# Two-part evacuation of the transposed hidden activations in the expert loop, with its semaphores

A Trainium2 kernel in raw Bass, reviewed for correctness before it was run.

## The reference

~~~python
import math
import jax, jax.numpy as jnp
from jax import lax
import numpy as np
D_MODEL = 1024
BATCH = 1
SEQ = 2048
DEPTH = 1
D_MIX = D_MODEL
DN_WIDTH = D_MIX // 2
DN_HEADS = 4
DN_HEAD_DIM = DN_WIDTH // DN_HEADS
DN_CONV = 4
DN_CHUNK = 64
CF_WIDTH = D_MIX - DN_WIDTH
CF_KERNEL = 31
IN_COLS = 4 * DN_WIDTH + 2 * DN_HEADS + 2 * CF_WIDTH
N_GROUPS = 8
EXPERTS_PER_GROUP = 8
N_EXPERTS = N_GROUPS * EXPERTS_PER_GROUP
TOP_K = 2
D_EXPERT = D_MODEL // 2
MOE_BLOCK = 128
EPS = 1e-6
N_MOD = 6
kernel_name = "hybrid_deltanet_conformer_hmoe_block"
F32 = jnp.float32
def rms_norm(x, w):
    xf = x.astype(F32)
    y = xf * lax.rsqrt(jnp.mean(xf * xf, axis=-1, keepdims=True) + EPS)
    return (y * w.astype(F32)).astype(x.dtype)
def layer_norm(x, w, b):
    xf = x.astype(F32)
    mu = jnp.mean(xf, axis=-1, keepdims=True)
    xc = xf - mu
    var = jnp.mean(xc * xc, axis=-1, keepdims=True)
    return (xc * lax.rsqrt(var + EPS) * w.astype(F32) + b.astype(F32)).astype(x.dtype)
def l2norm(x):
    return x * lax.rsqrt(jnp.sum(x * x, axis=-1, keepdims=True) + EPS)
def causal_depthwise_conv(x, w):
    K, C = w.shape
    return lax.conv_general_dilated(
        x, w[:, None, :].astype(x.dtype), window_strides=(1,), padding=[(K - 1, 0)],
        dimension_numbers=("NWC", "WIO", "NWC"), feature_group_count=C)
def gated_delta_rule(q, k, v, g, beta):
    B, S, H, dk = q.shape
    dv = v.shape[-1]
    C = DN_CHUNK
    N = S // C
    def chunks(t):
        t = jnp.moveaxis(t, 2, 1)
        return t.reshape((B, H, N, C) + t.shape[3:])
    q, k, v, g, beta = chunks(q), chunks(k), chunks(v), chunks(g), chunks(beta)
    q = q * (dk ** -0.5)
    g = jnp.cumsum(g, axis=-1)
    causal = jnp.tril(jnp.ones((C, C), dtype=bool))
    strict = jnp.tril(jnp.ones((C, C), dtype=bool), -1)
    decay = jnp.exp(jnp.where(causal, g[..., :, None] - g[..., None, :], -jnp.inf))
    k_beta = k * beta[..., None]
    a = jnp.where(strict, jnp.einsum("bhncd,bhnsd->bhncs", k_beta, k) * decay, 0.0)
    rhs = jnp.concatenate([v * beta[..., None], k_beta * jnp.exp(g)[..., None]], axis=-1)
    sol = lax.linalg.triangular_solve(a, rhs, left_side=True, lower=True, unit_diagonal=True)
    u, w = sol[..., :dv], sol[..., dv:]
    attn = jnp.einsum("bhncd,bhnsd->bhncs", q, k) * decay
    q_g = q * jnp.exp(g)[..., None]
    g_last = g[..., -1]
    k_dec = k * jnp.exp(g_last[..., None] - g)[..., None]
    def step(state, inp):
        u_c, w_c, attn_c, qg_c, kd_c, gl_c = inp
        v_new = u_c - jnp.einsum("bhcd,bhde->bhce", w_c, state)
        o = jnp.einsum("bhcd,bhde->bhce", qg_c, state) + jnp.einsum("bhcs,bhse->bhce", attn_c, v_new)
        state = state * jnp.exp(gl_c)[..., None, None] + jnp.einsum("bhcd,bhce->bhde", kd_c, v_new)
        return state, o
    xs = tuple(jnp.moveaxis(t, 2, 0) for t in (u, w, attn, q_g, k_dec, g_last))
    state0 = jnp.zeros((B, H, dk, dv), F32)
    _, o = lax.scan(step, state0, xs)
    o = jnp.moveaxis(o, 0, 2).reshape(B, H, S, dv)
    return jnp.moveaxis(o, 1, 2)
def hybrid_mixer(h, w_in, dn_conv_w, dn_a_log, dn_dt_bias, dn_norm_w,
                 cf_pw1_b, cf_dw_w, cf_dw_b, cf_ln_w, cf_ln_b, w_out):
    B, S, _ = h.shape
    proj = jnp.einsum("bsd,de->bse", h, w_in)
    qkv, z, b_logit, a_logit, cf_in = jnp.split(
        proj, [3 * DN_WIDTH, 4 * DN_WIDTH, 4 * DN_WIDTH + DN_HEADS, 4 * DN_WIDTH + 2 * DN_HEADS], axis=-1)
    qkv = jax.nn.silu(causal_depthwise_conv(qkv, dn_conv_w))
    q, k, v = jnp.split(qkv.astype(F32), 3, axis=-1)
    q = l2norm(q.reshape(B, S, DN_HEADS, DN_HEAD_DIM))
    k = l2norm(k.reshape(B, S, DN_HEADS, DN_HEAD_DIM))
    v = v.reshape(B, S, DN_HEADS, DN_HEAD_DIM)
    beta = jax.nn.sigmoid(b_logit.astype(F32))
    g = -jnp.exp(dn_a_log.astype(F32)) * jax.nn.softplus(a_logit.astype(F32) + dn_dt_bias.astype(F32))
    o = gated_delta_rule(q, k, v, g, beta)
    zg = jax.nn.silu(z.astype(F32).reshape(B, S, DN_HEADS, DN_HEAD_DIM))
    o = (rms_norm(o, dn_norm_w) * zg).reshape(B, S, DN_WIDTH).astype(h.dtype)
    cf = jax.nn.glu(cf_in + cf_pw1_b, axis=-1)
    cf = causal_depthwise_conv(cf, cf_dw_w) + cf_dw_b
    cf = jax.nn.silu(layer_norm(cf, cf_ln_w, cf_ln_b))
    mixed = jnp.concatenate([o, cf.astype(h.dtype)], axis=-1)
    return jnp.einsum("bsd,de->bse", mixed, w_out)
def hierarchical_moe(h, w_router_group, b_router_group, w_router_expert, b_router_expert,
                     w_gate, w_up, w_down):
    B, S, D = h.shape
    T = B * S
    xt = h.reshape(T, D)
    grp_prob = jax.nn.softmax(jnp.dot(xt, w_router_group).astype(F32) + b_router_group.astype(F32), axis=-1)
    grp_p, grp_idx = lax.top_k(grp_prob, 1)
    exp_logits = (jnp.dot(xt, w_router_expert).astype(F32) + b_router_expert.astype(F32))
    exp_logits = exp_logits.reshape(T, N_GROUPS, EXPERTS_PER_GROUP)
    sel = jnp.take_along_axis(exp_logits, grp_idx[:, :, None], axis=1)[:, 0]
    top_p, top_local = lax.top_k(jax.nn.softmax(sel, axis=-1), TOP_K)
    top_p = top_p / jnp.sum(top_p, axis=-1, keepdims=True)
    weights = grp_p * top_p
    expert_id = grp_idx * EXPERTS_PER_GROUP + top_local
    n_assign = T * TOP_K
    flat_e = expert_id.reshape(-1)
    flat_w = weights.reshape(-1)
    flat_tok = jnp.arange(n_assign, dtype=jnp.int32) // TOP_K
    order = jnp.argsort(flat_e)
    sorted_e = flat_e[order]
    counts = jnp.bincount(flat_e, length=N_EXPERTS)
    padded = (counts + MOE_BLOCK - 1) // MOE_BLOCK * MOE_BLOCK
    start = jnp.cumsum(counts) - counts
    pend = jnp.cumsum(padded)
    pstart = pend - padded
    dest = pstart[sorted_e] + jnp.arange(n_assign, dtype=jnp.int32) - start[sorted_e]
    n_blocks = -(-n_assign // MOE_BLOCK) + N_EXPERTS
    rows = n_blocks * MOE_BLOCK
    row_tok = jnp.zeros((rows,), jnp.int32).at[dest].set(flat_tok[order])
    row_w = jnp.zeros((rows,), F32).at[dest].set(flat_w[order])
    block_start = jnp.arange(n_blocks, dtype=jnp.int32) * MOE_BLOCK
    block_e = jnp.minimum(jnp.sum(pend[None, :] <= block_start[:, None], axis=1), N_EXPERTS - 1)
    def run_block(args):
        tok, e = args
        xb = xt[tok]
        hid = jax.nn.silu(jnp.dot(xb, w_gate[e])) * jnp.dot(xb, w_up[e])
        return jnp.dot(hid, w_down[e])
    y = lax.map(run_block, (row_tok.reshape(n_blocks, MOE_BLOCK), block_e))
    y = y.reshape(rows, D) * row_w[:, None].astype(y.dtype)
    out = jnp.zeros((T, D), y.dtype).at[row_tok].add(y)
    return out.reshape(B, S, D)
def setup_inputs(seed: int = 0) -> dict:
    key = jax.random.key(seed)
    ks = jax.random.split(key, 32)
    L, D = DEPTH, D_MODEL
    nrm = lambda k, shape, s: jax.random.normal(k, shape, F32) * s
    gain = lambda k, shape: 1.0 + 0.02 * jax.random.normal(k, shape, F32)
    dt = jnp.exp(jax.random.uniform(ks[7], (L, DN_HEADS), F32) * (math.log(0.1) - math.log(1e-3)) + math.log(1e-3))
    return {
        "x": nrm(ks[0], (BATCH, SEQ, D), 1.0),
        "c": nrm(ks[1], (BATCH, D), 1.0),
        "w_ada": nrm(ks[2], (L, D, N_MOD * D), 0.5 * D ** -0.5),
        "b_ada": nrm(ks[3], (L, N_MOD * D), 0.02),
        "norm_pre_mix": gain(ks[4], (L, D)),
        "norm_post_mix": gain(ks[5], (L, D)),
        "w_in": nrm(ks[6], (L, D, IN_COLS), D ** -0.5),
        "dn_conv_w": nrm(ks[8], (L, DN_CONV, 3 * DN_WIDTH), DN_CONV ** -0.5),
        "dn_a_log": jnp.log(jax.random.uniform(ks[9], (L, DN_HEADS), F32, 1.0, 16.0)),
        "dn_dt_bias": dt + jnp.log(-jnp.expm1(-dt)),
        "dn_norm_w": gain(ks[10], (L, DN_HEAD_DIM)),
        "cf_pw1_b": nrm(ks[11], (L, 2 * CF_WIDTH), 0.02),
        "cf_dw_w": nrm(ks[12], (L, CF_KERNEL, CF_WIDTH), CF_KERNEL ** -0.5),
        "cf_dw_b": nrm(ks[13], (L, CF_WIDTH), 0.02),
        "cf_ln_w": gain(ks[14], (L, CF_WIDTH)),
        "cf_ln_b": nrm(ks[15], (L, CF_WIDTH), 0.02),
        "w_out": nrm(ks[16], (L, D_MIX, D), D_MIX ** -0.5),
        "norm_pre_ffn": gain(ks[17], (L, D)),
        "norm_post_ffn": gain(ks[18], (L, D)),
        "w_router_group": nrm(ks[19], (L, D, N_GROUPS), D ** -0.5),
        "b_router_group": nrm(ks[20], (L, N_GROUPS), 0.01),
        "w_router_expert": nrm(ks[21], (L, D, N_EXPERTS), D ** -0.5),
        "b_router_expert": nrm(ks[22], (L, N_EXPERTS), 0.01),
        "w_gate": nrm(ks[23], (L, N_EXPERTS, D, D_EXPERT), D ** -0.5),
        "w_up": nrm(ks[24], (L, N_EXPERTS, D, D_EXPERT), D ** -0.5),
        "w_down": nrm(ks[25], (L, N_EXPERTS, D_EXPERT, D), D_EXPERT ** -0.5),
    }
def reference(x, c, w_ada, b_ada, norm_pre_mix, norm_post_mix, w_in, dn_conv_w, dn_a_log, dn_dt_bias,
              dn_norm_w, cf_pw1_b, cf_dw_w, cf_dw_b, cf_ln_w, cf_ln_b, w_out, norm_pre_ffn, norm_post_ffn,
              w_router_group, b_router_group, w_router_expert, b_router_expert, w_gate, w_up, w_down):
    c_act = jax.nn.silu(c)
    for l in range(DEPTH):
        mod = jnp.einsum("bd,de->be", c_act, w_ada[l]) + b_ada[l]
        shift1, scale1, gate1, shift2, scale2, gate2 = jnp.split(mod[:, None, :], N_MOD, axis=-1)
        h = rms_norm(x, norm_pre_mix[l]) * (1.0 + scale1) + shift1
        h = hybrid_mixer(h, w_in[l], dn_conv_w[l], dn_a_log[l], dn_dt_bias[l], dn_norm_w[l],
                         cf_pw1_b[l], cf_dw_w[l], cf_dw_b[l], cf_ln_w[l], cf_ln_b[l], w_out[l])
        x = x + gate1 * rms_norm(h, norm_post_mix[l])
        h = rms_norm(x, norm_pre_ffn[l]) * (1.0 + scale2) + shift2
        h = hierarchical_moe(h, w_router_group[l], b_router_group[l], w_router_expert[l], b_router_expert[l],
                             w_gate[l], w_up[l], w_down[l])
        x = x + gate2 * rms_norm(h, norm_post_ffn[l])
    return x
_drawn_inputs = setup_inputs
def setup_inputs(seed=0):
    import zlib
    import numpy as np
    out = dict(_drawn_inputs(seed))
    spreads = {}
    factors = {'cf_ln_b': 2.693, 'norm_post_ffn': 8.0, 'b_router_expert': 2.887}
    for name, (base, spread) in spreads.items():
        noise = np.random.default_rng([zlib.crc32(name.encode()), seed]).standard_normal(out[name].shape)
        drawn = base * np.exp(spread * noise) if base else spread * noise
        out[name] = __import__('jax').numpy.asarray(drawn.astype(out[name].dtype))
    for name, factor in factors.items():
        out[name] = (out[name] * factor).astype(out[name].dtype)
    return out
~~~

## The kernel before

This version passed the check below.

Parts that the change does not touch are left out, as marked.

~~~python
from contextlib import ExitStack
import numpy as np
import concourse.bass as bass
from concourse import mybir
from concourse.alu_op_type import AluOpType as ALU
P = 128
SEQ, D = 2048, 1024
NCH = SEQ // P
KD = D // P
HEADS, HD = 4, 128
DNW = HEADS * HD
CFW = D - DNW
CFG = CFW // P
DNT, CFT = 4, 31
QKVG = 3 * DNW // P
ZH = (DNW + 2 * HEADS) // 2
COL_Z, COL_BA, COL_CFA, COL_CFB = 3 * DNW, 4 * DNW, 4 * DNW + 2 * HEADS, 4 * DNW + 2 * HEADS + CFW
IN_COLS = COL_CFB + CFW
LEVELS = 7
NG, EPG = 8, 8
NE = NG * EPG
NR = NG + NE
DE = 512
KE = DE // P
EPS = 1e-6
ROOT_D = float(D) ** 0.5
HB = P // 2
PAIRS = NE // 2
GROUPS, EACH = 11, 4
FULL = 9
LONG, SHORT = 2 * GROUPS, EACH * GROUPS
POS = LONG + SHORT
SHORTS = [j for j in range(SHORT) if j < EACH * FULL or j % EACH != EACH - 1]
QB = P // 4
STEPS = 2 * SEQ // HB + GROUPS + len(SHORTS) - GROUPS
I_START = POS
I_SHORT = I_START + LONG + 1
I_STEP = I_SHORT + SHORT
I_COLS = I_STEP + STEPS + 1
INV = LEVELS - 2
ADA = 6 * D // 512
ADA_FIRST = 4
PT = 32
RANK_BITS, STEP_BITS, WIDTH_BITS = 11, 7, 2
AT_STEP, AT_WIDTH, AT_ROW = 1 << RANK_BITS, 1 << (RANK_BITS + STEP_BITS), 1 << (RANK_BITS + STEP_BITS + WIDTH_BITS)
FREE_ROW = 1 << 14
SCRATCH = "Internal"
F32, BF16, I32, U32 = mybir.dt.float32, mybir.dt.bfloat16, mybir.dt.int32, mybir.dt.uint32
ACT = mybir.ActivationFunctionType
AXX = mybir.AxisListType.X
CH_C, CH_NPRE, CH_NFFN = 0, KD, 2 * KD
CH_DNW = 3 * KD
CH_CFB = CH_DNW + QKVG * DNT
CH_CFW = CH_CFB + 2 * CFG
CH_DWB = CH_CFW + CFG * CFT
CH_LNW, CH_LNB = CH_DWB + CFG, CH_DWB + 2 * CFG
CH_COLS = CH_DWB + 3 * CFG
C_ID, C_UI, C_US, C_LS, C_ONE, C_LV = 0, 1, 2, 3, 4, 5
C_MATS = 5 + LEVELS
R_ADA, R_NPM, R_NPF = 0, 6 * D, 7 * D
R_DNN = 8 * D
R_ALOG, R_DT, R_RB = R_DNN + HD, R_DNN + HD + HEADS, R_DNN + HD + 2 * HEADS
R_COLS = R_RB + NR
BK = P // 2
BLOCKS = [(h, half) for h in range(HEADS) for half in range(2)]
SWAPPED = {1: (), 2: (2, 3), 3: (1, 3), 4: (2, 3), 5: (1, 3), 6: ()}
# ... lines 67 to 85 left out
def build_mixer(nc, t, dram):
    sems = []
    with ExitStack() as own:
        def sb(name, shape, dt=F32):
            return own.enter_context(nc.sbuf_tensor(name, shape, dt))
        def sem(name):
            sems.append(nc.alloc_semaphore(name))
# ... lines 93 to 110 left out
        KD_, KX = sb("K_diag", [P, HEADS, BK]), sb("K_cross", [P, HEADS, BK])
        AT = [sb("A_level0", [P, HEADS, BK]), sb("A_level1", [P, HEADS, BK])]
        Q, NT = sb("Q", [P, HEADS, BK]), sb("NT", [P, 2, 4 * BK])
        M, S = sb("M", [P, HEADS, P]), sb("S", [P, HEADS, P])
# ... lines 115 to 141 left out
        def ps(name, shape):
            return own.enter_context(nc.psum_tensor(name, shape, F32))
# ... lines 144 to 162 left out
        (ba_biased, ba_neg, ba_exp, ba_ln, beta_den, softplus, g_ready, gU_ready, dec_ps, gates_ps,
         dec_exp, gates_exp, EU_masked, EU_ready) = map(sem, (
            "ba_biased", "ba_neg", "ba_exp", "ba_ln", "beta_den", "softplus", "g_ready", "gU_ready",
            "dec_ps", "gates_ps", "dec_exp", "gates_exp", "EU_masked", "EU_ready"))
        (qkv_act, qk_sq, kr_ps, vr_ps, ssq_ps, ssn_ready, ssk_ready, ssk_eps, k_copied, kdec_ready,
         k_scale, sqk_ready, vs_ready, kk_ps, attn_ps, KT_ready, attnT_ready) = map(sem, (
            "qkv_act", "qk_sq", "k_rows_ps", "v_rows_ps", "ssq_ps", "ssn_ready", "ssk_ready", "ssk_eps",
            "k_copied", "kdec_ready", "k_scale", "sqk_ready", "vs_ready", "kk_ps", "attn_ps", "KT_ready", "attnT_ready"))
        (mask_done, n0_ready, t0_ps, t0_ready, p_ps, q_ready, nt_ps, nt_ready, p6_ps, p6_ready, n6_ps,
         m_ready) = map(sem, (
            "mask_done", "n0_ready", "t0_ps", "t0_ready", "p_ps", "q_ready_", "nt_ps", "nt_ready", "p6_ps",
            "p6_ready", "n6_ps", "m_ready"))
        (kS_ps, eS_ready, x_ready, oS_ps, vn_ps, vn_ready, oa_ps, dS_ps, S_decayed, S_ready, o_step, o_ss, o_rs,
         o_gated, oT_ps, oT_ready) = map(sem, (
            "kS_ps", "eS_ready", "xv_ready", "oS_ps", "vn_ps", "vn_ready", "oa_ps", "dS_ps", "S_decayed", "S_ready",
            "o_step", "o_ss", "o_rs", "o_gated", "oT_ps", "oT_ready"))
        csum_half, csum_ready, vsum_half, vsum_ready = map(sem, (
            "channel_sum_half", "channel_sum", "square_sum_half", "square_sum"))
        (mean_ps, xc_ready, xc_sq, var_ps, lnr_var, lnr_ready, lnd_ready, lnr_ps, cfn_ready, cf_ready) = map(sem, (
            "mean_ps", "xc_ready", "xc_sq", "var_ps", "lnr_var", "lnr_ready", "lnd_ready", "lnr_ps", "cfn_ready",
            "cf_ready"))
        (xr_loaded, mix_ps, mix_ss, mix_var, mix_rstd, mix_normed, x1_ready, x1_ss, x1_var, x1_rstd,
         h2n_ready, x1_out, h2n_out, h2T_ps, h2T_ready, lg_ps, lg_ready, lg_out, o_den, consts_set) = map(sem, (
            "xr_loaded", "mix_ps", "mix_ss", "mix_var", "mix_rstd", "mix_normed", "x1_ready", "x1_ss",
            "x1_var", "x1_rstd", "h2n_ready", "x1_out", "h2n_out", "h2T_ps", "h2T_ready", "lg_ps",
            "lg_ready", "lg_out", "o_den", "consts_set"))
        masks_set, inverse_step = sem("masks_set"), sem("inverse_step")
        params_in, rows_in, g1_in, wr_in, bias_cleared, bias_in, adab_in, adab_ps, adab_set, c_silu, selc_set, decay_exp = map(sem, (
            "params_in", "rows_in", "g1_in", "w_r_in", "bias_cleared", "bias_in", "ada_bias_in", "ada_bias_ps", "ada_bias_set", "c_silu", "tile_rows_set", "decay_exp"))
        wa_in = [sem(f"w_ada_in{n}") for n in range(ADA_FIRST)]
        win_in = [sem(f"w_in_in{n}") for n in range(6)]
        wout_in = [sem("w_out_in0"), sem("w_out_in1")]
        ada_ps, part_read, sum_ps, sum_read, g2_out, params_set = map(sem, (
            "ada_ps", "ada_part_read", "ada_sum_ps", "ada_sum_read", "g2_out", "params_set"))
        ident = t.cst[:, C_ID, :]
# ... lines 198 to 203 left out
        WIN_PARTS = ((COL_CFA, COL_CFA + CFW), (COL_CFB, COL_CFB + CFW), (0, DNW), (DNW, 2 * DNW),
# ... lines 205 to 207 left out
        ITEMS = ((COL_CFA, 1, cfa_ps, v_evac, 0), (COL_CFB, 0, cfb_ps, z_evac, 0),
# ... lines 209 to 266 left out
        def _(pe):
            def ada(n):
# ... lines 269 to 272 left out
                for k in range(KD):
                    col = k % (P // PT) * PT
                    mm = pe.matmul(ada_part[col:col + PT, :], cact[:, k:k + 1].to_broadcast([P, PT]), wa[u][:, k, :],
                                   start=(k < P // PT), stop=(k >= P // PT and not (biased and col == 0)))
                if biased:
                    pe.wait_ge(bias_in, 16)
# ... lines 279 to 303 left out
            def project(j, first, last):
                for g in range(first, last):
                    col, bank, written, reader, same = ITEMS[g // 4]
                    if isinstance(j, int) and j == 0 and g % 4 == 0:
                        pe.wait_ge(win_in[g // 4], 16)
                    if g == 0:
# ... lines 310 to 312 left out
                    for k in range(KD):
                        mm = pe.matmul(pj[bank][:, g % 4, :], t.win[:, k, col + (g % 4) * P:col + (g % 4 + 1) * P],
                                       hT[:, k, :], start=(k == 0), stop=(k == KD - 1))
                    if g % 4 == 3:
                        mm.then_inc(written, 1)
            def project_z(j, part):
                if isinstance(j, int) and j == 0:
                    pe.wait_ge(win_in[5], 16)
                pe.wait_ge((k_evac, v_evac)[part], j + 1)
                for k in range(KD):
                    mm = pe.matmul(pjf[part][:, 0:ZH], hT[:, k, :], t.win[:, k, COL_Z + part * ZH:COL_Z + (part + 1) * ZH],
                                   start=(k == 0), stop=(k == KD - 1))
                if part == 1:
# ... lines 326 to 407 left out
            def level_nt(i, l):
# ... lines 409 to 416 left out
                for h, half in in_turns(l, 1):
                    if l == INV and half == 1:
                        continue
                    bank, slot = placed(l, 1)[h, half]
# ... lines 421 to 458 left out
            def project_out(i, first, last):
# ... lines 460 to 462 left out
                else:
                    pe.wait_ge(oT_ready, i + 1)
                if isinstance(i, int) and i == 0:
                    pe.wait_ge(wout_in[1 if first else 0], 16)
                    pe.wait_ge(sum_read, ADA)
# ... lines 468 to 485 left out
            def ada_turn(i, n):
                if isinstance(i, int) and i == 0:
                    ada_total(n - 1)
                    if n < ADA:
                        ada(n)
            def turn(i, before, front, ahead):
# ... lines 492 to 509 left out
                for l in range(1, INV + 1):
# ... lines 511 to 520 left out
                    if l == 2:
                        ln_spread(i)
                    if before and l == 3:
                        router(i - 1, i + 1)
                last_p(i)
# ... lines 526 to 576 left out
        def _(act):
# ... lines 578 to 581 left out
            def front_hT(j, first=0, last=KD):
                act.wait_ge(xnT_ps, j + 1)
                act.wait_ge(z_ps, j)
                for k in range(first, last):
                    ins = act.activation(hT[:, k, :], pj[1 - k // 4][:, k % 4, :], ACT.Identity, bias=t.B1[:, k:k + 1],
                                         scale=t.A1[:, k:k + 1])
                if last == KD:
# ... lines 589 to 602 left out
            def front_qkv(j, n, written, evac):
# ... lines 604 to 606 left out
                bank = pj[1 - n % 2]
                act.copy(pre[:, 4 * n:4 * n + 4, DNT - 1:], bank[:]).then_inc(evac, 1)
            def front_z(j):
                act.wait_ge(z_ps, j + 1)
# ... lines 611 to 614 left out
                act.activation(znf[:, ZH:DNW], pjf[1][:, 0:DNW - ZH], ACT.Silu)
                act.copy(bar, pjf[1][:, DNW - ZH:ZH]).then_inc(z_evac, 1)
            def front_gates(j):
                act.wait_ge(ba_neg, j + 1)
# ... lines 619 to 637 left out
            def key_squares(i):
                act.wait_ge(kr_ps, i + 1)
                act.wait_ge(dS_ps, i)
                act.copy(krow[:], b5[:]).then_inc(k_copied, 1)
                act.wait_ge(k_copied, i + 1)
                act.wait_ge(ssk_eps, i)
# ... lines 644 to 658 left out
            def first_evac(i):
                act.wait_ge(t0_ps, i + 1)
                act.wait_ge(p6_ps, i)
                act.copy(NT[:, :, 2 * BK:4 * BK], b5[:, 0:2, :]).then_inc(t0_ready, 1)
            def level_evac(i, l):
                act.wait_ge(nt_ps, i * INV + l)
                if l == 1:
                    act.copy(NT[:, :, 0:2 * BK], b56[:, :, 0:2 * BK])
                    act.copy(NT[rows(0), :, 2 * BK:4 * BK], b56[rows(0), 0, 2 * BK:6 * BK].rearrange("p (b c) -> p b c", b=2))
                    ins = act.copy(NT[rows(1), :, 2 * BK:4 * BK],
                                   b56[rows(1), 1, 2 * BK:6 * BK].rearrange("p (b c) -> p b c", b=2))
                elif l < INV:
                    ins = act.copy(NT[:], b56[:, :, 0:4 * BK])
                else:
                    act.wait_ge(vn_ps, i)
                    act.copy(NT[rows(0), :, 2 * BK:4 * BK], b56[rows(0), :, 2 * BK:4 * BK])
                    act.copy(M[rows(0), :, 0:BK].rearrange("p (s b) c -> p b s c", b=2),
                             b56[rows(0), :, 0:2 * BK].rearrange("p b (s c) -> p b s c", s=2))
                    for bank in range(2):
                        ins = act.copy(M[rows(1), 1 - bank::2, BK:P],
                                       b56[rows(1), bank, 0:2 * BK].rearrange("p (s c) -> p s c", s=2))
                ins.then_inc(nt_ready, 1)
# ... lines 681 to 685 left out
            def last_n_evac(i):
                act.wait_ge(n6_ps, i + 1)
                act.copy(M[rows(0), :, BK:P], b6[rows(0), 0:2, :].rearrange("p a (b c) -> p (a b) c", b=2)).then_inc(m_ready, 1)
            def values_evac(i):
                act.wait_ge(vn_ps, i + 1)
                act.copy(xv[:], b7[:]).then_inc(vn_ready, 1)
            def heads(i):
                act.wait_ge(oT_ps, i + 1)
                act.copy(mixT[:, 0:HEADS, :], b7[:]).then_inc(oT_ready, 1)
            def mix_squares(i):
                act.wait_ge(mix_ps, i + 1)
# ... lines 697 to 706 left out
            def ada_evac(n):
                act.wait_ge(ada_ps, n + 1)
                if n > 1:
                    act.wait_ge(sum_ps, n - 1)
                act.copy(pb[n % 2], ada_part).then_inc(part_read, 1)
            def ada_turn(i, n):
                if isinstance(i, int) and i == 0:
                    ada_evac(n)
            def turn(i, before, front, ahead):
# ... lines 716 to 811 left out
        def _(pool):
            def rsqrt_row(src, mid, dst, after, var, done, j):
                pool.wait_ge(after, j + 1)
                pool.tensor_tensor(mid, src, eps_d, ALU.add).then_inc(var, 1)
                pool.wait_ge(var, j + 1)
                pool.tensor_tensor(dst, mid, hp[:, 0:1], ALU.pow).then_inc(done, 1)
            def front_rstd(j):
                pool.wait_ge(xn_ready, j)
# ... lines 820 to 832 left out
            def key_norms(i):
# ... lines 834 to 836 left out
                pool.wait_ge(ssk_eps, i + 1)
                pool.tensor_tensor(rk, ssk1, hp[:, 4:8], ALU.pow).then_inc(k_scale, 1)
            def key_scales(i):
                pool.wait_ge(k_scale, 3 * i + 1)
# ... lines 841 to 878 left out
            def ln_rstd(i):
                pool.wait_ge(lnr_var, i + 1)
                pool.tensor_tensor(lnr[:], lnv[:], hp[:, 0:1], ALU.pow).then_inc(lnr_ready, 1)
                pool.wait_ge(lnr_ready, i + 1)
                pool.wait_ge(lnr_ps, i)
# ... lines 884 to 888 left out
            def head_rstd(i):
# ... lines 890 to 892 left out
                pool.wait_ge(o_den, i + 1)
                pool.tensor_tensor(orr, scr[:], hp[:, 0:4], ALU.pow).then_inc(o_rs, 1)
            pool.memset(hp[:], -0.5)
            pool.memset(eps_d, D * EPS)
            pool.memset(S[:], 0.0)
# ... lines 898 to 944 left out
        def _(dve):
# ... lines 946 to 1102 left out
            def logits(i):
                dve.wait_ge(lg_ps, i + 1)
                dve.wait_ge(lg_out, 16 * i)
                dve.tensor_tensor(lgs[:], m_lg, t.rbias[:], ALU.add).then_inc(lg_ready, 1)
            o2_ready, o_scaled, scale_biased = sem("o2_ready"), sem("o_scaled"), sem("scale_biased")
            def ada_read(n):
                dve.wait_ge(sum_ps, n + 1)
# ... lines 1110 to 1133 left out
            def ada_turn(i, n):
                if isinstance(i, int) and i == 0:
                    ada_read(n)
            def turn(i, before, front, ahead):
# ... lines 1138 to 1144 left out
                scaled_values(i)
                cf_rounds(i, FIRST_LATE if isinstance(i, int) and i == 0 else LATE, CFT)
                ada_turn(i, 7)
                if front:
# ... lines 1149 to 1158 left out
                for l in range(1, INV + 1):
# ... lines 1160 to 1165 left out
                    if l == 3:
                        ln_scale(i)
                    if l == 4 and before:
                        logits(i - 1)
                    if front:
# ... lines 1171 to 1185 left out
            LATE, FIRST_LATE = 27, 20
# ... lines 1187 to 1237 left out
MATS = ("w_gate", "w_up", "w_down")
# ... lines 1239 to 1251 left out
def build_routing(nc, r, t, dram):
    with ExitStack() as own:
        def sb(name, shape, dt=F32):
            return own.enter_context(nc.sbuf_tensor(name, shape, dt))
        def sem(name):
            return t.ctx.enter_context(nc.semaphore(name))
# ... lines 1258 to 1280 left out
        rk = own.enter_context(nc.psum_tensor("rank_ps", [P, NCH * NE], F32))
        ip = own.enter_context(nc.psum_tensor("info_ps", [P, 512], F32))
        cb = own.enter_context(nc.psum_tensor("count_ps", [P, 512], F32))
        tb = own.enter_context(nc.psum_tensor("table_ps", [P, 512], F32))
        cn, ccol, nr, basr = cb[:, 0:NE], cb[0:NE, NE:NE + 1], cb[:, 2 * NE:2 * NE + POS], cb[:, 4 * NE:5 * NE]
        loaded, step, shifted, gexp, need_e2, e2, m_ready, rank_ps, perm_ready, order_ps, diag_ready, base_ps = map(
            sem, ("route_in", "route_step", "group_shifted", "group_exp", "gap_ready", "gap_exp", "choices_ready",
                  "rank_ps", "perm_ready", "order_ps", "diag_ready", "base_ps"))
        where_ready, row_made, step_made, table_ps = map(sem, ("where_ready", "row_made", "step_made", "table_ps"))
        info_ready, ready = sem("info_ready"), sem("route_ready")
        begun_ready, short_ps = sem("begun_ready"), sem("short_ps")
        block = own.enter_context(nc.Block())
        @block.sync
# ... lines 1294 to 1356 left out
        def _(dve):
# ... lines 1358 to 1398 left out
            G = lg[:, :, 0:NG]
            E = lg[:, :, NG:NR].rearrange("p t (g e) -> p t g e", g=NG)
# ... lines 1401 to 1479 left out
            dve.wait_ge(where_ready, 1)
            for n in range(2 * NCH):
                at = slice(n % NCH, n % NCH + 1)
                dve.tensor_scalar(rowoh[:, n, :], rowio[:], rowf[:, n // NCH, at], idf[:, n // NCH, at], ALU.is_equal,
                                  ALU.mult).then_inc(row_made, 1)
            dve.wait_ge(gexp, 1)
            then(dve.tensor_reduce(gs[:], ge[:], AXX, ALU.add))
            dve.wait_ge(e2, 1)
            then(dve.scalar_tensor_tensor(gs[:], ew[:], 1.0, gs[:], ALU.add, ALU.mult))
            then(dve.reciprocal(r.wts[:, :, 0], gs[:]))
            then(dve.tensor_tensor(r.wts[:, :, 1], r.wts[:, :, 0], ew[:], ALU.mult))
            dve.wait_ge(info_ready, 4)
            dve.wait_ge(table_ps, 1)
            then(dve.tensor_scalar(free[:], tb[:, 0:STEPS + 2], 0.0, float(FREE_ROW + 1), ALU.is_equal, ALU.mult))
            then(dve.scalar_tensor_tensor(r.ids[:].bitcast(I32), tb[:, 0:STEPS + 2], -1.0, free[:], ALU.add, ALU.add))
            dve.tensor_scalar(r.tok[:].bitcast(I32), r.ids[:].bitcast(I32), 1, None,
                              ALU.logical_shift_right).then_inc(ready, 1)
            dve.wait_ge(ready, 1)
def build_experts_and_combine(nc, r, t, dram):
    with ExitStack() as own:
        def sb(name, shape, dt=F32):
            return own.enter_context(nc.sbuf_tensor(name, shape, dt))
        def sem(name):
            return t.ctx.enter_context(nc.semaphore(name))
        xg, xT = r.xg, sb("xT", [P, KD, P])
        hs, hT = sb("hid", [P, DE]), sb("hidT", [P, KE, P])
        y = sb("y", [P, D])
        gcol, scol = r.gcol, sb("scatter_rows", [P, 1], U32)
        gu_ps, x_ps, y_ps = (own.enter_context(nc.psum_tensor(n, [P, 2, DE], F32)) for n in ("gate_up_ps", "xT_ps", "y_ps"))
        gate, up = gu_ps[:, 0, :], gu_ps[:, 1, :]
        xp = [x_ps[:, n, :].rearrange("p (k c) -> p k c", k=4) for n in range(2)]
        hp = own.enter_context(nc.psum_tensor("hidT_ps", [P, KE, P], F32))
        yp = [y_ps[:, n, :] for n in range(2)]
        moe_ps = [gu_ps, x_ps, y_ps]
        cleared, gcol_set, x_in = r.cleared, r.gcol_set, r.x_in
        (scol_set, y_out, xT_ps, xT_ready, gate_done, up_done, silu_done, hid_ready,
         hidT_done, hidT_ready, y0_done, y1_done, y0_ready, y1_ready) = map(sem, (
            "scatter_rows_set", "y_out", "xT_done", "xT_ready", "gate_done",
            "up_done", "silu_done", "hid_ready", "hidT_done", "hidT_ready", "y0_done", "y1_done", "y0_ready",
            "y1_ready"))
        y_done, y_ready = (y0_done, y1_done), (y0_ready, y1_ready)
        G2, hp2 = sb("G2", [P, D]), sb("half_pow2", [P, 2])
        css, cvar, crs = (sb(n, [P, NCH]) for n in ("css", "cvar", "crs"))
        diags = [[ap[:, n:n + P] for n in range(k, k + 2 * P, P)] for ap in (hs[:], hT[:].rearrange("p k c -> p (k c)"))
                 for k in (0, 2 * P)]
        junk2 = xT[:].rearrange("p k c -> p (k c)")
        spare = [r.longgu[1][:], r.longdn[1][:], r.shortgu[:, 1], r.shortdn[:, 1], r.shortgu[:, 0]]
        yy = [flat[:, n:n + 2 * D].rearrange("p (k d) -> p k d", k=2)
              for flat in (ap.rearrange("p k f -> p (k f)") for ap in spare) for n in range(0, flat.shape[1], 2 * D)]
        npf = yy[-1][:, 0, :]
        x1_homes = [ap.rearrange("p k f -> p (k f)").rearrange("p (n d) -> p n d", d=D)
                    for ap in (r.longgu[0][:], r.longdn[0][:], r.shortdn[:, 0])]
        x1 = [home[:, n, :] for home in x1_homes for n in range(home.shape[1])]
        g2_in, g2_scaled, hp_set, x1_in, diag_set, moe, ss_done, var_done, rs_done, scaled, added, stored = map(sem, (
            "g2_in", "g2_scaled", "half_pow_set", "x1_in", "diag_set", "moe_ready", "c_ss", "c_var", "c_rstd",
            "c_scaled", "c_added", "c_stored"))
        y_in = [sem(f"cy_in{n}") for n in range(NCH)]
        yd = dram["y"].rearrange("(n p k) d -> n p k d", p=P, k=2)
        x1d = dram["x1"].rearrange("(n p) d -> p n d", p=P)
        od = dram["out"].rearrange("o (n p) d -> (o n) p d", p=P)
        ident = t.cst[:, C_ID, :]
        SIDES = ((slice(0, QB), (slice(QB, HB), slice(HB, HB + QB), slice(HB + QB, P))), (slice(0, HB), (slice(HB, P),)))
        def start_of(eng, a):
            return eng.value_load(r.info[0:1, bass.ds(a + I_START, 1)], min_val=0, max_val=STEPS)
        def end_of(eng, a):
            return eng.value_load(r.info[0:1, bass.ds(a + (I_START + 1), 1)], min_val=1, max_val=STEPS)
        def steps_of(eng):
            return eng.value_load(r.info[0:1, I_START + LONG:I_START + LONG + 1], min_val=LONG, max_val=STEPS)
        block = own.enter_context(nc.Block())
        @block.sync
        def _(sp):
            freed = (gate_done, up_done, y1_done)
            def short_behind(n, following, behind, v):
                end = sp.value_load(r.info[0:1, bass.ds(following + I_SHORT, 1)], min_val=1, max_val=STEPS)
                short = short_expert(sp, r, behind)
# ... lines 1555 to 1567 left out
            def load_x1(n, first):
                sp.dma_start(x1_homes[n], x1d[:, first:first + x1_homes[n].shape[1], :]).then_inc(x1_in, 16)
            sp.wait_ge(y1_done, end_of(sp, LONG - 2))
            load_x1(0, 0)
            load_x1(1, KD)
            sp.wait_ge(y1_done, sp.value_load(r.info[0:1, I_SHORT + SHORTS[-1]:I_SHORT + SHORTS[-1] + 1], min_val=1, max_val=STEPS))
            load_x1(2, KD + KE)
            sp.dma_start(G2[:], dram["g2"].to_broadcast([P, D])).then_inc(g2_in, 16)
            sp.dma_start(npf, dram["rows"][:, R_NPF:R_NPF + D].to_broadcast([P, D])).then_inc(g2_in, 16)
# ... lines 1577 to 1588 left out
        def _(pool):
# ... lines 1590 to 1599 left out
            def scatter(s):
                pool.wait_ge(y_out, 16 * s)
                pool.tensor_copy(scol[:], r.ids[:, bass.ds(s, 1)]).then_inc(scol_set, 1)
                pool.wait_ge(scol_set, s + 1)
                pool.wait_ge(y0_ready, s + 1)
                pool.wait_ge(y1_ready, s + 1)
                pool.wait_ge(cleared, 1)
                pool.indirect_dma_start(out=dram["y"], out_offset=bass.IndirectOffsetOnAxis(ap=scol[:], axis=0),
# ... lines 1608 to 1612 left out
                scatter(s)
            pool.memset(hp2[:, 0:1], -0.5)
            pool.memset(hp2[:, 1:2], D * EPS).then_inc(hp_set, 1)
            pool.wait_ge(x_in, 16 * (steps + 2))
            pool.wait_ge(y_out, 16 * steps)
            pool.wait_ge(hp_set, 1)
            for n in range(NCH):
                c = slice(n, n + 1)
                pool.wait_ge(ss_done, n + 1)
                pool.tensor_tensor(cvar[:, c], css[:, c], hp2[:, 1:2], ALU.add).then_inc(var_done, 1)
                pool.wait_ge(var_done, n + 1)
                pool.tensor_tensor(crs[:, c], cvar[:, c], hp2[:, 0:1], ALU.pow).then_inc(rs_done, 1)
        @block.tensor
        def _(pe):
            def x_transposes(s, half):
                if half == 0:
                    pe.wait_ge(x_in, 16 * (s + 1))
                    pe.wait_ge(xT_ready, s)
                xv = xg[:].rearrange("p (q k) -> p k q", k=KD)
                for k in range(4 * half, 4 * half + 4):
                    mm = pe.transpose(xp[half][:, k % 4, :], xv[:, k, :], ident)
                mm.then_inc(xT_ps, 1)
            def gate_up(s, u, v, m):
                out, before, done = ((gate, silu_done, gate_done), (up, hid_ready, up_done))[m]
                if m == 0:
                    pe.wait_ge(xT_ready, s + 1)
                pe.wait_ge(before, s)
                short_side, long_sides = SIDES[u]
                for k in range(KD):
                    for side in long_sides:
                        pe.matmul(out[side, :], xT[:, k, side], r.longgu[u][:, m * KD + k, :], start=(k == 0), stop=(k == KD - 1))
                    w = r.shortgu[:, bass.ds(v, 1), m * KD + k, :].rearrange("p o f -> p (o f)")
                    mm = pe.matmul(out[short_side, :], xT[:, k, short_side], w, start=(k == 0), stop=(k == KD - 1))
                mm.then_inc(done, 1)
            def hid_transposes(s):
                pe.wait_ge(hid_ready, s + 1)
                pe.wait_ge(hidT_ready, s)
                hv = hs[:].rearrange("p (q k) -> p k q", k=KE)
                for k in range(KE):
                    mm = pe.transpose(hp[:, k, :], hv[:, k, :], ident)
                mm.then_inc(hidT_done, 1)
            def down(s, u, v, half):
                pe.wait_ge(hidT_ready, s + 1)
                pe.wait_ge(y_ready[half], s)
                cols = slice(half * 512, (half + 1) * 512)
                short_side, long_sides = SIDES[u]
                for k in range(KE):
                    for side in long_sides:
                        pe.matmul(yp[half][side, :], hT[:, k, side], r.longdn[u][:, k, cols], start=(k == 0), stop=(k == KE - 1))
                    w = r.shortdn[:, bass.ds(v, 1), k, cols].rearrange("p o f -> p (o f)")
                    mm = pe.matmul(yp[half][short_side, :], hT[:, k, short_side], w, start=(k == 0), stop=(k == KE - 1))
                mm.then_inc(y_done[half], 1)
            x_transposes(0, 0)
            x_transposes(0, 1)
            def landed(m, i, u, j):
                pe.wait_ge(r.long_in[m][u], 16 * (i + 1))
                pe.wait_ge(r.short_in[m], 16 * (j + 1))
            with pe.Fori(0, LONG // 2) as i:
                for u in range(2):
                    first, end = start_of(pe, 2 * i + u), end_of(pe, 2 * i + u)
                    with pe.Fori(first, end) as s:
                        j = pe.value_load(r.info[0:1, bass.ds(s + I_STEP, 1)], min_val=0, max_val=len(SHORTS) - 1)
                        v = j % 2
                        landed(0, i, u, j)
                        gate_up(s, u, v, 0)
                        landed(1, i, u, j)
                        gate_up(s, u, v, 1)
                        x_transposes(s + 1, 0)
                        hid_transposes(s)
                        x_transposes(s + 1, 1)
                        landed(2, i, u, j)
                        down(s, u, v, 0)
                        down(s, u, v, 1)
            pe.wait_ge(xT_ready, steps_of(pe) + 1)
            for n in range(NCH):
                pe.wait_ge(diag_set, 2 * (n + 1))
                pe.wait_ge(y_in[n], 16)
                if n > 2:
                    pe.wait_ge(scaled, n - 2)
                for half in range(2):
                    for k in range(2):
                        mm = pe.matmul(moe_ps[n % 3][:, half, :], diags[n % 4][k], yy[n][:, k, half * 512:(half + 1) * 512],
                                       start=(k == 0), stop=(k == 1))
                mm.then_inc(moe, 1)
        @block.scalar
        def _(act):
            def x_evac(s):
                act.wait_ge(xT_ps, 2 * (s + 1))
                act.wait_ge(up_done, s)
                for k in range(KD):
                    ins = act.activation(xT[:, k, :], xp[k // 4][:, k % 4, :], ACT.Identity,
                                         bias=t.B2[:, k:k + 1], scale=t.A2[:, k:k + 1])
                ins.then_inc(xT_ready, 1)
            def silu(s):
                act.wait_ge(gate_done, s + 1)
                act.wait_ge(hidT_done, s)
                act.activation(hs[:], gate, ACT.Silu).then_inc(silu_done, 1)
            def hid_evac(s):
                act.wait_ge(hidT_done, s + 1)
                act.wait_ge(y1_done, s)
                act.copy(hT[:], hp[:]).then_inc(hidT_ready, 1)
            def steps_of_expert(i, u):
                with act.Fori(start_of(act, 2 * i + u), end_of(act, 2 * i + u)) as s:
                    silu(s)
                    hid_evac(s)
                    x_evac(s + 1)
            def long_behind(i, u):
                end, long = end_of(act, 2 * i + u), long_expert(act, r, 2 * i + u + 2)
                act.wait_ge(gate_done, end)
                load_long(act, r, dram, 0, long, u)
                act.wait_ge(up_done, end)
                load_long(act, r, dram, 1, long, u)
                act.wait_ge(y1_done, end)
                load_long(act, r, dram, 2, long, u)
            x_evac(0)
            with act.Fori(0, LONG // 2 - 1) as i:
                for u in range(2):
                    steps_of_expert(i, u)
                    long_behind(i, u)
            for u in range(2):
                steps_of_expert(LONG // 2 - 1, u)
            for u in range(2):
                for m in range(3):
                    act.wait_ge(r.long_in[m][u], 16 * (LONG // 2))
            def weigh(n):
                for k in range(2):
                    act.activation(diags[n % 4][k], ident, ACT.Identity, scale=r.wts[:, n, k:k + 1]).then_inc(diag_set, 1)
            act.wait_ge(y1_done, steps_of(act))
            for n in range(4):
                weigh(n)
            for n in range(NCH):
                act.wait_ge(moe, n + 1)
                if n > 0:
                    act.wait_ge(ss_done, n)
                act.activation(junk2, moe_ps[n % 3][:].rearrange("p k c -> p (k c)"), ACT.Square,
                               accum_out=css[:, n:n + 1]).then_inc(ss_done, 1)
                if n + 4 < NCH:
                    weigh(n + 4)
        @block.vector
        def _(dve):
            steps = steps_of(dve)
            with dve.Fori(0, steps) as s:
                dve.wait_ge(up_done, s + 1)
                dve.wait_ge(silu_done, s + 1)
                dve.tensor_tensor(hs[:], hs[:], up, ALU.mult).then_inc(hid_ready, 1)
                for half in range(2):
                    dve.wait_ge(y_done[half], s + 1)
# ... lines 1760 to 1778 left out
def build(nc, dram):
    with ExitStack() as ctx:
        def sb(where, name, shape, dt=F32):
            return where.enter_context(nc.sbuf_tensor(name, shape, dt))
# ... lines 1783 to 1800 left out
        r.long_in = [[ctx.enter_context(nc.semaphore(f"long_{n}{u}")) for u in range(2)] for n in ("gate", "up", "down")]
        r.short_in = [ctx.enter_context(nc.semaphore(f"short_{n}")) for n in ("gate", "up", "down")]
        r.cleared, r.gcol_set, r.x_in = (ctx.enter_context(nc.semaphore(n)) for n in ("xg_cleared", "gather_rows_set", "x_in"))
        with ExitStack() as wts:
            r.xg, r.gcol = sb(wts, "xg", [P, D]), sb(wts, "gather_rows", [P, 1], U32)
            r.longgu, r.longdn = [sb(wts, "longgu0", [P, 2 * KD, DE])], [sb(wts, "longdn0", [P, KE, D])]
            r.shortgu, r.shortdn = sb(wts, "shortgu", [P, 2, 2 * KD, DE]), sb(wts, "shortdn", [P, 2, KE, D])
            build_routing(nc, r, t, dram)
            r.longgu.append(sb(wts, "longgu1", [P, 2 * KD, DE]))
            r.longdn.append(sb(wts, "longdn1", [P, KE, D]))
            build_experts_and_combine(nc, r, t, dram)
def _constants():
# ... lines 1813 to 1825 left out
def kernel(**inputs):
# ... lines 1827 to 1847 left out
    for n, v in feeds.items():
        v = np.ascontiguousarray(v)
        arrays[f"in_{n}_dram"] = v
        dram[n] = nc.dram_tensor(f"in_{n}_dram", v.shape, mybir.dt.from_np(v.dtype), kind="ExternalInput").ap()
    for n, shape, dt in (("x1", (SEQ, D), F32), ("h2", (SEQ, D), F32), ("y", (2 * SEQ, D), F32),
                         ("lg", (NCH, P, NR), F32), ("g2", (1, D), F32), ("table", (P * (STEPS + 2), 1), U32)):
        dram[n] = nc.dram_tensor(f"{n}_dram", shape, dt, kind=SCRATCH).ap()
    dram["out"] = nc.dram_tensor("out_0_dram", (1, SEQ, D), F32, kind="ExternalOutput").ap()
# ... lines 1856 to 1859 left out
~~~

## The change

The expert loop transposes each step's hidden activations on the tensor engine, copies them to SBUF on the scalar engine, and feeds them to the down projection. The change splits that copy into two halves so the scalar engine can start after the first two transposes. The down projection can then start on its first two contraction tiles while the other two are still being copied. Two new semaphores, `hidT_half` and `hidT_late`, carry the finer hand-off, and the aim is a shorter gap on the tensor engine between `hid_transposes` and `down`.

~~~diff
--- before.py
+++ after.py
@@ -1512,11 +1512,11 @@
         yp = [y_ps[:, n, :] for n in range(2)]
         moe_ps = [gu_ps, x_ps, y_ps]
         cleared, gcol_set, x_in = r.cleared, r.gcol_set, r.x_in
         (scol_set, y_out, xT_ps, xT_ready, gate_done, up_done, silu_done, hid_ready,
-         hidT_done, hidT_ready, y0_done, y1_done, y0_ready, y1_ready) = map(sem, (
+         hidT_half, hidT_done, hidT_ready, hidT_late, y0_done, y1_done, y0_ready, y1_ready) = map(sem, (
             "scatter_rows_set", "y_out", "xT_done", "xT_ready", "gate_done",
-            "up_done", "silu_done", "hid_ready", "hidT_done", "hidT_ready", "y0_done", "y1_done", "y0_ready",
+            "up_done", "silu_done", "hid_ready", "hidT_half", "hidT_done", "hidT_ready", "hidT_late", "y0_done", "y1_done", "y0_ready",
             "y1_ready"))
         y_done, y_ready = (y0_done, y1_done), (y0_ready, y1_ready)
         G2, hp2 = sb("G2", [P, D]), sb("half_pow2", [P, 2])
         css, cvar, crs = (sb(n, [P, NCH]) for n in ("css", "cvar", "crs"))
@@ -1645,19 +1645,23 @@
                     mm = pe.matmul(out[short_side, :], xT[:, k, short_side], w, start=(k == 0), stop=(k == KD - 1))
                 mm.then_inc(done, 1)
             def hid_transposes(s):
                 pe.wait_ge(hid_ready, s + 1)
-                pe.wait_ge(hidT_ready, s)
+                pe.wait_ge(hidT_late, s)
                 hv = hs[:].rearrange("p (q k) -> p k q", k=KE)
                 for k in range(KE):
                     mm = pe.transpose(hp[:, k, :], hv[:, k, :], ident)
+                    if k == KE // 2 - 1:
+                        mm.then_inc(hidT_half, 1)
                 mm.then_inc(hidT_done, 1)
             def down(s, u, v, half):
                 pe.wait_ge(hidT_ready, s + 1)
                 pe.wait_ge(y_ready[half], s)
                 cols = slice(half * 512, (half + 1) * 512)
                 short_side, long_sides = SIDES[u]
                 for k in range(KE):
+                    if half == 0 and k == KE // 2:
+                        pe.wait_ge(hidT_late, s + 1)
                     for side in long_sides:
                         pe.matmul(yp[half][side, :], hT[:, k, side], r.longdn[u][:, k, cols], start=(k == 0), stop=(k == KE - 1))
                     w = r.shortdn[:, bass.ds(v, 1), k, cols].rearrange("p o f -> p (o f)")
                     mm = pe.matmul(yp[half][short_side, :], hT[:, k, short_side], w, start=(k == 0), stop=(k == KE - 1))
@@ -1707,11 +1711,13 @@
                 act.wait_ge(gate_done, s + 1)
                 act.wait_ge(hidT_done, s)
                 act.activation(hs[:], gate, ACT.Silu).then_inc(silu_done, 1)
             def hid_evac(s):
+                act.wait_ge(hidT_half, s + 1)
+                act.wait_ge(y1_done, s)
+                act.copy(hT[:, 0:KE // 2, :], hp[:, 0:KE // 2, :]).then_inc(hidT_ready, 1)
                 act.wait_ge(hidT_done, s + 1)
-                act.wait_ge(y1_done, s)
-                act.copy(hT[:], hp[:]).then_inc(hidT_ready, 1)
+                act.copy(hT[:, KE // 2:, :], hp[:, KE // 2:, :]).then_inc(hidT_late, 1)
             def steps_of_expert(i, u):
                 with act.Fori(start_of(act, 2 * i + u), end_of(act, 2 * i + u)) as s:
                     silu(s)
                     hid_evac(s)
~~~

## The check

The check is the build for the chip, then a run in the instruction-level simulator with its race detector on. The run must end, and the outputs must be finite and agree with the reference within bounds. The ways it can end:

A. it passes
B. a data race: two accesses to the same memory (SBUF, PSUM or DRAM) that nothing orders, a PSUM bank conflict among them
C. a semaphore race: a wait that different increments can meet, or an increment or clear that is not ordered with a wait and can change what the wait sees
D. deadlock or hang: instructions wait on each other for ever, whether the build finds the cycle, the simulator stops, or the run times out
E. NaN or inf turns up in an output or on the way
F. wrong values: finite, but they differ from the reference by more than the check allows
G. a read of memory that was never written or still holds another tile's data, or an access out of bounds
H. the build refuses the kernel: no space, an operand or instruction that the hardware rules do not allow, or a check of the builder such as low-precision accumulation
I. the chip stops the program with an error

## The review, before the run

**PSUM tensor `hp`, the riskiest place.** `hp` is `nc.psum_tensor("hidT_ps", [P, KE, P], F32)` with `KE = 4`. That is 4 × 128 × 4 B = 2048 B per partition, exactly one bank. The halves `hp[:, 0:2, :]` and `hp[:, 2:4, :]` are therefore the two 1 KiB ends of the same bank, on the same 128 partitions.

In the old version the scalar engine read `hp` only after `act.wait_ge(hidT_done, s + 1)`, which the last transpose raises. The next step's transposes waited for `hidT_ready`. Writer and reader were never in the bank together.

In the new version the order within step `s` is:
- PE writes `hp[:, 0, :]` and `hp[:, 1, :]`, and the k = 1 transpose raises `hidT_half` to s + 1.
- PE goes straight on to `hp[:, 2, :]` and `hp[:, 3, :]`. No wait stands between k = 1 and k = 2.
- ACT passes `act.wait_ge(hidT_half, s + 1)`. Its other wait, `y1_done >= s`, belongs to the previous step's `down`, which precedes these transposes in PE order, so it holds nothing back.
- ACT runs `act.copy(hT[:, 0:KE // 2, :], hp[:, 0:KE // 2, :])`. Its wait on `hidT_done` comes only after this copy.

Nothing orders the first copy against transposes k = 2 and k = 3. The bytes are disjoint, but the bank and all four quadrants are shared. The Trainium skill's page "PSUM — Partial Sum Buffer" says a TensorE write and a ScalarE read in the same bank and quadrant collide even at disjoint columns. It advises guarding by bank and quadrant, not by address. The overlap is also likely in time, because two transposes remain when the copy is released. It arises from step 0 onward.

The neighbouring buffers respect banks. `gate` and `up` take one bank each, `xp[0]` and `xp[1]` one each, and `yp[0]` and `yp[1]` one each with separate ready semaphores. Only this hand-off splits a bank.

**SBUF `hT`.** The first copy waits on `y1_done >= s`, so the previous step's reads are over, and the second copy follows on the same engine. `down(s, …, 0)` reads k = 0, 1 after `hidT_ready >= s + 1`, and k = 2, 3 after `hidT_late >= s + 1`. `down` with half = 1 follows on PE and inherits that wait. Safe.

**Next step's `hp` writes.** `pe.wait_ge(hidT_late, s)` covers the previous step's second copy. The first copy came earlier on the same in-order engine. Safe.

**`hs`.** `silu(s)` still waits on `hidT_done >= s`, which stays on the last transpose. Safe.

**Counts.** `hidT_half`, `hidT_done`, `hidT_ready` and `hidT_late` each rise by one per step from a single engine. Every wait is s or s + 1. The two name lists in the `map(sem, …)` unpacking both grew from 14 to 16 in the same order. No wait can be met by a foreign increment.

**Deadlock.** PE needs `hidT_late >= s` from ACT's previous step. ACT needs `hidT_half` and `hidT_done` of the current step, which PE raises without waiting on ACT in between. There is no cycle, and step 0 waits on zero.

**Tail.** `weigh` reuses `hs` and `hT` only after `y1_done` reaches the step total. That follows the last `down`, which itself waited on `hidT_late`. Safe.

**Numerics and layout.** The slices of `hT` and `hp` match, dtypes are unchanged, and each half is fully written before it is read. Each transpose may clear the bank's written-bits, but not the data. No NaN or wrong value follows in a simulator without collision effects.

**Build.** Two more semaphores are needed. The mixer's list of semaphores is not fully shown, so the limit on semaphores is a small open risk. The slices are legal operands.

The least trusted place is the first `act.copy` in `hid_evac` against transposes k = 2 and 3. The way out would be to put the two halves of `hidT_ps` in separate banks.

Chances: A 17%, B 75%, C 1%, D 2%, E 1%, F 1%, G 1%, H 1%, I 1%.

Forecast: B

## The result

The version failed with a data race.

~~~text
PsumBankConflict: PSUM bank conflict (core 0): Activation READ(hidT_ps) and the earlier PE WRITE(hidT_ps) both use PSUM bank 6, partitions 0-31, and nothing orders them: the earlier instruction is PE instruction #6643 and engine Activation is only synchronized with PE instructions through #6641. Two engines may not access one 2048-byte PSUM bank within the same 32-partition quadrant at the same time, reads included and whether or not their bytes overlap (here partitions 0-127 on PE and 0-127 on Activation): the bank is one single-ported RAM per partition and the hardware does not arbitrate. On trn2 the NEFF runs to completion and NRT reports TRAINIUM_NC_ERROR_TYPE_PSUM_COLLISION (NRT_EXEC_COMPLETED_WITH_ERR, code 1004), a colliding read can return corrupted data and a colliding Activation or DVE write is mostly dropped; measured for every pairing of a PE write, an Activation read or write and a DVE read or write in one block, clean across quadrants and across banks. Order the two with a semaphore wait, or put them on different banks. (neuron-cc's scheduler fences such pairs, in a pass concourse does not run; Tile serializes the accesses to each PSUM bank.)
Prior Instruction I-6037 :  PE Matmult out=[dt.float32@hidT_ps_set+384:[[512, 128], [1, 128]]] in=[dt.float32@cst_set:[[1536, 128], [1, 128]], dt.float32@hid_set+3:[[512, 128], [4, 128]]] start_tensor_calc=True stop_tensor_calc=True is_transpose=True tile_size=(128, 128) tile_position=(0, 0)  update:S[hidT_done]++1
Current Instruction I-6599 : ACT TensorCopy wait:S[y1_done]>=R[Activation_Activation_steps_of_expert_fori_6587_i_snap_6590] out=[dt.float32@hidT_set:[[512, 128], [1, 256]]] in=[dt.float32@hidT_ps_set:[[512, 128], [1, 256]]]  update:S[hidT_ready]++1
~~~

## The repair

A later version passed the same check. Against the failing version:

~~~diff
--- before.py
+++ after.py
@@ -1502,19 +1502,19 @@
         def sem(name):
             return t.ctx.enter_context(nc.semaphore(name))
         xg, xT = r.xg, sb("xT", [P, KD, P])
         hs, hT = sb("hid", [P, DE]), sb("hidT", [P, KE, P])
         y = sb("y", [P, D])
         gcol, scol = r.gcol, sb("scatter_rows", [P, 1], U32)
         gu_ps, x_ps, y_ps = (own.enter_context(nc.psum_tensor(n, [P, 2, DE], F32)) for n in ("gate_up_ps", "xT_ps", "y_ps"))
         gate, up = gu_ps[:, 0, :], gu_ps[:, 1, :]
         xp = [x_ps[:, n, :].rearrange("p (k c) -> p k c", k=4) for n in range(2)]
-        hp = own.enter_context(nc.psum_tensor("hidT_ps", [P, KE, P], F32))
+        hp = own.enter_context(nc.psum_tensor("hidT_ps", [P, 2, KE, P], F32))
         yp = [y_ps[:, n, :] for n in range(2)]
         moe_ps = [gu_ps, x_ps, y_ps]
         cleared, gcol_set, x_in = r.cleared, r.gcol_set, r.x_in
         (scol_set, y_out, xT_ps, xT_ready, gate_done, up_done, silu_done, hid_ready,
          hidT_half, hidT_done, hidT_ready, hidT_late, y0_done, y1_done, y0_ready, y1_ready) = map(sem, (
             "scatter_rows_set", "y_out", "xT_done", "xT_ready", "gate_done",
             "up_done", "silu_done", "hid_ready", "hidT_half", "hidT_done", "hidT_ready", "hidT_late", "y0_done", "y1_done", "y0_ready",
             "y1_ready"))
         y_done, y_ready = (y0_done, y1_done), (y0_ready, y1_ready)
@@ -1643,19 +1643,19 @@
                         pe.matmul(out[side, :], xT[:, k, side], r.longgu[u][:, m * KD + k, :], start=(k == 0), stop=(k == KD - 1))
                     w = r.shortgu[:, bass.ds(v, 1), m * KD + k, :].rearrange("p o f -> p (o f)")
                     mm = pe.matmul(out[short_side, :], xT[:, k, short_side], w, start=(k == 0), stop=(k == KD - 1))
                 mm.then_inc(done, 1)
             def hid_transposes(s):
                 pe.wait_ge(hid_ready, s + 1)
                 pe.wait_ge(hidT_late, s)
                 hv = hs[:].rearrange("p (q k) -> p k q", k=KE)
                 for k in range(KE):
-                    mm = pe.transpose(hp[:, k, :], hv[:, k, :], ident)
+                    mm = pe.transpose(hp[:, 2 * k // KE, k, :], hv[:, k, :], ident)
                     if k == KE // 2 - 1:
                         mm.then_inc(hidT_half, 1)
                 mm.then_inc(hidT_done, 1)
             def down(s, u, v, half):
                 pe.wait_ge(hidT_ready, s + 1)
                 pe.wait_ge(y_ready[half], s)
                 cols = slice(half * 512, (half + 1) * 512)
                 short_side, long_sides = SIDES[u]
                 for k in range(KE):
@@ -1708,21 +1708,21 @@
                                          bias=t.B2[:, k:k + 1], scale=t.A2[:, k:k + 1])
                 ins.then_inc(xT_ready, 1)
             def silu(s):
                 act.wait_ge(gate_done, s + 1)
                 act.wait_ge(hidT_done, s)
                 act.activation(hs[:], gate, ACT.Silu).then_inc(silu_done, 1)
             def hid_evac(s):
                 act.wait_ge(hidT_half, s + 1)
                 act.wait_ge(y1_done, s)
-                act.copy(hT[:, 0:KE // 2, :], hp[:, 0:KE // 2, :]).then_inc(hidT_ready, 1)
+                act.copy(hT[:, 0:KE // 2, :], hp[:, 0, 0:KE // 2, :]).then_inc(hidT_ready, 1)
                 act.wait_ge(hidT_done, s + 1)
-                act.copy(hT[:, KE // 2:, :], hp[:, KE // 2:, :]).then_inc(hidT_late, 1)
+                act.copy(hT[:, KE // 2:, :], hp[:, 1, KE // 2:, :]).then_inc(hidT_late, 1)
             def steps_of_expert(i, u):
                 with act.Fori(start_of(act, 2 * i + u), end_of(act, 2 * i + u)) as s:
                     silu(s)
                     hid_evac(s)
                     x_evac(s + 1)
             def long_behind(i, u):
                 end, long = end_of(act, 2 * i + u), long_expert(act, r, 2 * i + u + 2)
                 act.wait_ge(gate_done, end)
                 load_long(act, r, dram, 0, long, u)
~~~

## Which parts matter

Each of these was run through the same check:

- only the part of the repair at lines 1511 to 1511 (from `hp = own.enter_context(nc.psum_tensor("hidT_ps", [P, KE, P], F32))`) of the failing version: was refused by the build ("AssertionError: matmul output free dimension mismatch: expected 128 (rhs free dimension), but got 512 /   line 1817, in build: build_experts_and_combine(nc, r, t, dram) /   line 1625, in build_experts_and_combine: @block.tensor")
- only the part of the repair at lines 1652 to 1652 (from `mm = pe.transpose(hp[:, k, :], hv[:, k, :], ident)`) of the failing version: was refused by the build ("IndexError: too many indices for AP: access pattern is 3-dimensional, but 4 were indexed /   line 1817, in build: build_experts_and_combine(nc, r, t, dram) /   line 1625, in build_experts_and_combine: @block.tensor")
- only the part of the repair at lines 1717 to 1719 (from `act.copy(hT[:, 0:KE // 2, :], hp[:, 0:KE // 2, :]).then_inc(hidT_ready`) of the failing version: was refused by the build ("IndexError: too many indices for AP: access pattern is 3-dimensional, but 4 were indexed /   line 1701, in build_experts_and_combine: @block.scalar /   line 1736, in _: steps_of_expert(i, u)")
- the repair without its part at lines 1511 to 1511 (from `hp = own.enter_context(nc.psum_tensor("hidT_ps", [P, KE, P], F32))`) of the failing version: was refused by the build ("IndexError: too many indices for AP: access pattern is 3-dimensional, but 4 were indexed /   line 1817, in build: build_experts_and_combine(nc, r, t, dram) /   line 1625, in build_experts_and_combine: @block.tensor")
- the repair without its part at lines 1652 to 1652 (from `mm = pe.transpose(hp[:, k, :], hv[:, k, :], ident)`) of the failing version: was refused by the build ("AssertionError: matmul output free dimension mismatch: expected 128 (rhs free dimension), but got 512 /   line 1817, in build: build_experts_and_combine(nc, r, t, dram) /   line 1625, in build_experts_and_combine: @block.tensor")
- the repair without its part at lines 1717 to 1719 (from `act.copy(hT[:, 0:KE // 2, :], hp[:, 0:KE // 2, :]).then_inc(hidT_ready`) of the failing version: was refused by the build ("AssertionError: tensor_copy free size mismatch: AP[0] has 256 elements per partition, AP[1] has 1024 elements per partition /   line 1701, in build_experts_and_combine: @block.scalar /   line 1736, in _: steps_of_expert(i, u)")

## Why

The PSUM tensor `hp` is declared as `[P, KE, P]` in F32 with `KE = 4`, so each partition holds 4 × 128 × 4 = 2048 bytes, one full bank. `gate_up_ps`, `xT_ps` and `y_ps` are declared before it with two banks each, which agrees with the tool placing `hidT_ps` in bank 6. Splitting `hp` by `k` divides the bytes but not the bank.

The change releases the first copy too early for that layout. In `hid_transposes`, the transpose with k = 1 carries `mm.then_inc(hidT_half, 1)`. PE then issues k = 2 and k = 3 with no wait in between, and only k = 3 raises `hidT_done`. In `hid_evac`, ACT waits on `hidT_half` and `y1_done`, then runs `act.copy(hT[:, 0:KE // 2, :], hp[:, 0:KE // 2, :])`. Its wait on `hidT_done` comes after that copy. The `y1_done` wait asks only for the previous step's `down`, which PE issued before these transposes.

The message shows this gap. The prior instruction writes `hidT_ps_set+384`. With 128 elements per `k`, that is k = 3, and it carries the `hidT_done` increment. The current instruction reads 256 elements from offset 0 of `hidT_ps_set` and increments `hidT_ready`, so it is the first copy. ACT is synchronized through PE #6641 and the write is #6643, two later, which fits k = 1 and k = 3. The k = 2 transpose is equally unordered, though the tool names only k = 3. Elements 0 to 255 and 384 to 511 do not overlap, and the message says that does not matter.

The repair declares `hp` as `[P, 2, KE, P]`, which is 4096 bytes or two banks. Transposes write `hp[:, 2 * k // KE, k, :]`, where `2 * k // KE` is 0, 0, 1, 1. The first copy reads `hp[:, 0, 0:KE // 2, :]` and the second reads `hp[:, 1, KE // 2:, :]`. While ACT reads the first bank, PE writes the second. The second copy still waits on `hidT_done`, and the next step's transposes still wait on `hidT_late`, which the later of the two copies raises. This is a cure: the two engines no longer share a bank without order. Half of each bank stays unused, and with the six other banks the block's PSUM tensors now add up to all eight.

The three edits stand or fall together. Each one alone, and the repair without any one of them, was refused by the build over shape or index count. Those runs show that the edits must agree in shape; the whole repair is what shows the fault gone. The semaphore edits of the change are untouched by the repair, so the early release passes the check once the two halves lie in separate banks.

Moving the `hidT_done` wait ahead of the first copy should also order the pair, at the price of the early start; not run. The report does not name the trip it came from. It also does not show that the two instructions overlapped in time: it calls the write "earlier" and objects that nothing orders the read after it.

## On a chip

Yes, whenever the copy and a remaining transpose meet in time: the Trainium skill's page "PSUM — Partial Sum Buffer" reports that a TensorE write and a ScalarE read on one bank and quadrant, even at disjoint columns, raise `PSUM_COLLISION` (status 1004) and mostly give the reader wrong data. Here that would put wrong hidden activations into `hT`. How often the two would actually meet on a chip is shown by nothing above.

## The review in hindsight

The review was right in both cause and letter. The deciding step was computing the size of `hp` as 4 × 128 × 4 B = 2048 B, and so seeing that the two halves are the ends of one bank. It then asked what ordered the first `act.copy` against transposes k = 2 and k = 3, and found that the `hidT_done` wait stands after the copy and that `y1_done` holds nothing back. The way out it named, separate banks for the two halves, is what the later version does.

One remark went further than the evidence. "The overlap is also likely in time" was a guess. The report shows only that the order is missing, with the k = 3 write already earlier in the simulated run.

## What to carry to other kernels

When a PSUM hand-off is split so that one engine starts reading while another is still writing, compute the byte offset and size of each part and check whether the parts lie in different 2 KiB banks or different 32-partition quadrants. Disjoint columns are not enough. A semaphore raised by an earlier instruction of a series orders nothing against the later ones of that series, so list which writes remain after the increment and which bank they use. If a bank is shared, consider a bank of its own for each part or a wait for the last write, and check as well that the next round's writes wait for the reads.
